# A change to a kernel

A Trainium2 kernel in raw Bass. Each change is traced through the code before it is run; then its result is given, and at the end why.

## The inputs

From the reference program:

~~~python
D_MODEL = 1024
BATCH = 1
SEQ = 256
DEPTH = 1
GRID_W = 64
EPS = 1e-6
GLA_HEADS = 4
GLA_DK = 64
GLA_DV = 128
GLA_RANK = 16
GLA_NORMALIZER = 16.0
GLA_CHUNK = 64
ATT_HEADS = 8
ATT_KV_HEADS = 2
ATT_DH = 64
Q_BLOCK = 128
ROPE_THETA = 10000.0
N_EXPERTS = 32
TOP_K = 4
D_FF = D_MODEL
SWIGLU_ALPHA = 1.702
SWIGLU_LIMIT = 7.0
EXPERT_BLOCK = 256
GLA_QK = GLA_HEADS * GLA_DK
GLA_V = GLA_HEADS * GLA_DV
ATT_Q = ATT_HEADS * ATT_DH
ATT_KV = ATT_KV_HEADS * ATT_DH
D_MIX = GLA_V + ATT_Q
IN_SPLITS = (GLA_QK, GLA_QK, GLA_V, GLA_V, GLA_RANK, GLA_RANK, ATT_Q, ATT_KV, ATT_KV)
D_IN = GLA_QK * 2 + GLA_V * 2 + GLA_RANK * 2 + ATT_Q + ATT_KV * 2
kernel_name = "hybrid_gla_axialgqa_moe_encoder"
_drawn_inputs = setup_inputs
def setup_inputs(seed: int = 0) -> dict:
    key = jax.random.key(seed)
    ks = jax.random.split(key, 20)
    f32 = jnp.float32
    L = DEPTH
    def nrm(k, shape, scale):
        return jax.random.normal(k, shape, f32) * scale
    def gain(k, shape):
        return 1.0 + 0.05 * jax.random.normal(k, shape, f32)
    return {
        "x": nrm(ks[0], (BATCH, SEQ, D_MODEL), 1.0),
        "mix_norm_g": gain(ks[1], (L, D_MODEL)),
        "w_in": nrm(ks[2], (L, D_MODEL, D_IN), D_MODEL ** -0.5),
        "w_gate_f": nrm(ks[3], (L, GLA_RANK, GLA_QK), GLA_RANK ** -0.5),
        "b_gate_f": nrm(ks[4], (L, GLA_QK), 0.1),
        "w_gate_b": nrm(ks[5], (L, GLA_RANK, GLA_QK), GLA_RANK ** -0.5),
        "b_gate_b": nrm(ks[6], (L, GLA_QK), 0.1),
        "gla_head_g": gain(ks[7], (L, GLA_DV)),
        "q_norm_g": gain(ks[8], (L, ATT_DH)),
        "k_norm_g": gain(ks[9], (L, ATT_DH)),
        "w_out": nrm(ks[10], (L, D_MIX, D_MODEL), D_MIX ** -0.5),
        "ffn_norm_g": gain(ks[11], (L, D_MODEL)),
        "w_router": nrm(ks[12], (L, D_MODEL, N_EXPERTS), D_MODEL ** -0.5),
        "b_router": nrm(ks[13], (L, N_EXPERTS), 0.01),
        "w1": nrm(ks[14], (L, N_EXPERTS, D_MODEL, 2 * D_FF), D_MODEL ** -0.5),
        "b1": nrm(ks[15], (L, N_EXPERTS, 2 * D_FF), 0.02),
        "w2": nrm(ks[16], (L, N_EXPERTS, D_FF, D_MODEL), D_FF ** -0.5),
        "b2": nrm(ks[17], (L, N_EXPERTS, D_MODEL), 0.02),
        "final_norm_g": gain(ks[18], (D_MODEL,)),
    }
def setup_inputs(seed=0):
    import zlib
    import numpy as np
    out = dict(_drawn_inputs(seed))
    spreads = {}
    factors = {'q_norm_g': 4.03, 'k_norm_g': 3.393, 'b1': 5.42, 'b2': 6.244}
    for name, (base, spread) in spreads.items():
        noise = np.random.default_rng([zlib.crc32(name.encode()), seed]).standard_normal(out[name].shape)
        drawn = base * np.exp(spread * noise) if base else spread * noise
        out[name] = __import__('jax').numpy.asarray(drawn.astype(out[name].dtype))
    for name, factor in factors.items():
        out[name] = (out[name] * factor).astype(out[name].dtype)
    return out
~~~

## The kernel

This version passes the check below. Parts that the changes do not touch are left out, as marked.

~~~python
from contextlib import ExitStack
import numpy as np
import concourse.bass as bass
from concourse import mybir
F32 = mybir.dt.float32
I32 = mybir.dt.int32
U32 = mybir.dt.uint32
BF16 = mybir.dt.bfloat16
ALU = mybir.AluOpType
ACT = mybir.ActivationFunctionType
AX = mybir.AxisListType
P = 128
SEQ = 256
TILES = SEQ // P
D = 1024
KD = D // P
EPS = 1e-6
GRID_W = 64
GLA_HEADS, DK, DV, RANK, CHUNK = 4, 64, 128, 16, 64
GLA_NORMALIZER = 16.0
CHUNKS = SEQ // CHUNK
HEADS, KV_HEADS, DH = 8, 2, 64
ROPE_THETA = 10000.0
EXPERTS, TOP_K, FF = 32, 4, 1024
ALPHA, LIMIT = 1.702, 7.0
GLA_QK, GLA_V, ATT_Q, ATT_KV = GLA_HEADS * DK, GLA_HEADS * DV, HEADS * DH, KV_HEADS * DH
C_GQ = 0
C_GK = C_GQ + GLA_QK
C_GV = C_GK + GLA_QK
C_GR = C_GV + GLA_V
C_ZG = C_GR + GLA_V
C_AQ = C_ZG + 2 * RANK
C_AK = C_AQ + ATT_Q
C_AV = C_AK + ATT_KV
D_IN = C_AV + ATT_KV
CAP = 64
GROUPS = P // CAP
ROUNDS = SEQ // CAP
FG = FF // GROUPS
SUB = FG // P
SLOTS = 16
SLOT = 2048
B1_ROWS = (32, 64)
FIN_G_ROW = 96
WORK = 14080
EARLY = 4
EARLY_AT = 37
PEELED = EARLY_AT + EARLY + SLOTS
W1_CHUNKS = KD
W2_CHUNKS = SUB
PER_EXPERT = W1_CHUNKS + W2_CHUNKS
UNROLL = 4
PER_BODY = UNROLL * PER_EXPERT
assert PER_BODY % SLOTS == 0 and EXPERTS % UNROLL == 0 and GROUPS * 1024 == SLOT
LOADS_PER_BODY = PER_BODY // SLOTS
assert all(c % PER_EXPERT for c in range(EARLY_AT, EARLY_AT + EARLY))
TABLE = ROUNDS * EXPERTS + UNROLL
ATT_PAIRS = HEADS // KV_HEADS
PARTS = 3
def shape_constants():
    p = np.arange(P)
    ident = np.eye(P)
    iota = np.tile(np.arange(CAP), (P, GROUPS))
    before = (p[:, None] < p[None, :]) * 1.0
    ones = np.ones((P, P))
    keep = np.tile((np.arange(2 * SEQ) % CHUNK != 0) * 1.0, (P, 1))
    half = DH // 4
    inv = ROPE_THETA ** (-np.arange(half, dtype=np.float32) / np.float32(half))
    token = np.arange(TILES)[None, :] * P + p[:, None]
    ang = np.stack([token // GRID_W, token % GRID_W], -1)[..., None].astype(np.float32) * inv.astype(np.float32)
    cos = np.cos(ang.astype(np.float32))
    sin = np.sin(ang.astype(np.float32))
    cos = np.stack([cos, cos], 3).reshape(P, TILES * DH)
    sin = np.stack([-sin, sin], 3).reshape(P, TILES * DH)
    return {
        "c_keep": [ident, iota, before, ones],
        "c_front": [keep, cos, sin],
    }
def encoder_layer(nc, x, w_in, w_out, w_router, w1, b1, w2, b2, gate_w, columns, rows, final_g,
                  c_keep, c_front, later, split, out):
    ctx = ExitStack()
    with ctx:
        def sb(name, shape, dt=F32):
            return ctx.enter_context(nc.sbuf_tensor(name, shape, dt))[tuple(slice(None) for _ in shape)]
        def sem(name):
            return ctx.enter_context(nc.semaphore(name))
        ring = sb("ring", [P, SLOTS * SLOT])
        h = sb("h", [P, TILES, D])
        tok = sb("tok", [P, TILES, D])
        ckeep = sb("ckeep", [P, 4 * P])
        ident, iota, before, ones = (ckeep[:, i * P:(i + 1) * P] for i in range(4))
        biases = sb("biases", [P, D])
        b2_sb = biases[0:EXPERTS, :]
        b1_sb = [biases[r:r + GROUPS, :] for r in B1_ROWS]
        split_sb = sb("split_sb", [P, P])
        wr_sb = sb("wr_sb", [P, KD, EXPERTS])
        col = sb("col", [P, 2 * KD + 4])
        mix_g, ffn_g, gate_b = col[:, 0:KD], col[:, KD:2 * KD], col[:, 2 * KD:2 * KD + 4]
        later_sb = sb("later_sb", [P, CHUNK], I32)
        stat = sb("stat", [P, 144])
        extra = sb("extra", [1, 4], I32)
        fin_g = biases[FIN_G_ROW:FIN_G_ROW + 1, :]
        work = sb("work", [P, WORK])
        class Carve:
            def __init__(self, base, start=0):
                self.base, self.at = base, start
# ... lines 107 to 124 left out
        QK = ATT_Q + ATT_KV
# ... lines 126 to 152 left out
        kk = decayed(4, 7, CHUNK)
        assert decayed.at <= 10 * SLOT
        w_in_sb = ring[:, 0:KD * D_IN].rearrange("p (k n) -> p k n", n=D_IN)
        w_out_att = ring[:, 12 * SLOT:14 * SLOT].rearrange("p (k n) -> p k n", n=D)
        w_out_gla = ring[:, 14 * SLOT:16 * SLOT].rearrange("p (k n) -> p k n", n=D)
        early = [work[:, KD * SEQ + i * SLOT:KD * SEQ + (i + 1) * SLOT] for i in range(EARLY)]
        back = Carve(work)
# ... lines 160 to 169 left out
        gate_t = back(TILES, TABLE)
# ... lines 171 to 183 left out
        hidT = back(SUB, P)
        part0 = back(TILES * D // 2).bitcast(BF16).rearrange("p (t d) -> p t d", d=D)
        gateT = back(SEQ)
        res = back(D // GROUPS)
        reuse = Carve(work, at_glu)
        left = reuse(TILES, D)
        assert back.at <= WORK
        parts12 = tok.bitcast(BF16).rearrange("p t (i d) -> p t i d", i=PARTS - 1)
        parts = [[part0[:, t, :]] + [parts12[:, t, i, :] for i in range(PARTS - 1)] for t in range(TILES)]
        bank = [ctx.enter_context(nc.psum_tensor(f"bank{i}", [P, 512], F32))[:, :] for i in range(8)]
        names = """x0_in x1_in ident_in col_in const_in w_out_att_in w_out_gla_in fin_g_in fin_g_ps stored
            sq_done var_done rstd_done xT_ps xT_v xT_a diag_done rms_ps rms_sb pass1 pass2 pass3
            zg_sb gqk_sb raw_sb raw_sq hvar_done hrstd_done rope_done wr_done
            gates_ps gates_sb gabs gln arg_done exp_done gla_ready kk_done
# ... lines 198 to 203 left out
            onehot_ready gathered xg_ready glu_ready sig_ready hid_ready combined
            gated_ready gatedT_ps gatedT_sb hidT_ps hidT_sb res_ready chunk_used
            y_done y_gained ysq ysum var3 rstd3 fin_a fin_v
            dve_step pool_step""".split()
        S = type("Semaphores", (), {n: sem(n) for n in names})
        win_in = [sem(f"win_in{k}") for k in range(KD)]
        slot_in = [sem(f"slot_in{s}") for s in range(SLOTS)]
        early_in = [sem(f"early_in{s}") for s in range(EARLY)]
        b1_in = [sem(f"b1_in{i}") for i in range(2)]
        Y = (0, 1, 3, 4)
        PAIR_BANKS = ((5, 2), (6, 7))
        block = ctx.enter_context(nc.Block())
        def slot_of(c):
            return (c - EARLY) % SLOTS
        def first_slot_of(c):
            return c % SLOTS
        def slot(s):
            return ring[:, s * SLOT:(s + 1) * SLOT]
        def by_half(chunk):
            return chunk.rearrange("p (j n) -> p j n", n=D)
        @block.sync
        def _(sp):
# ... lines 226 to 232 left out
                    sp.dma_start(cfront, c_front).then_inc(S.const_in, 16)
                    sp.dma_start(row, rows).then_inc(S.const_in, 16)
                    sp.dma_start(wg[0:2 * RANK, :], gate_w).then_inc(S.const_in, 16)
            sp.dma_start(later_sb, later).then_inc(S.const_in, 16)
            sp.dma_start(wr_sb, w_router.rearrange("p (k e) -> p k e", e=EXPERTS)).then_inc(S.const_in, 16)
            for r in B1_ROWS:
                sp.dma_start(split_sb[r:r + GROUPS, :], split).then_inc(S.const_in, 16)
            sp.dma_start(b2_sb, b2).then_inc(S.const_in, 16)
            sp.dma_start(fin_g, final_g).then_inc(S.fin_g_in, 16)
            def load_b1(n, e):
                sp.dma_start(b1_sb[n % 2].rearrange("j (g f) -> j g f", g=2),
                             b1[e].rearrange("(g j f) -> j g f", g=2, j=GROUPS)).then_inc(b1_in[n % 2], 16)
            load_b1(0, 0)
            load_b1(1, 1)
            for kv in range(KV_HEADS):
                sp.dma_start(w_out_att[kv * DH:(kv + 1) * DH, :, :],
                             w_out[GLA_V + kv * 4 * DH:GLA_V + (kv + 1) * 4 * DH, :].rearrange("(b p) n -> p b n", p=DH))\
                    .then_inc(S.w_out_att_in, 16)
            sp.dma_start(w_out_gla, w_out[0:GLA_V, :].rearrange("(k p) n -> p k n", p=P)).then_inc(S.w_out_gla_in, 16)
            def load(to, loaded, e, r):
                if r < W1_CHUNKS:
                    sp.dma_start(to, w1[e, r * P:(r + 1) * P, :]).then_inc(loaded, 16)
                else:
                    s = r - W1_CHUNKS
                    sp.dma_start(by_half(to), w2[e].rearrange("(j s p) n -> s p j n", j=GROUPS, p=P)[s]).then_inc(loaded, 16)
            def first_ring(s):
                load(slot(s), slot_in[s], s // PER_EXPERT, s % PER_EXPERT)
            def load_early(i):
                load(early[i], early_in[i], (EARLY_AT + i) // PER_EXPERT, (EARLY_AT + i) % PER_EXPERT)
# ... lines 262 to 280 left out
            def refill(it, used, e):
                c = SLOTS + used
                q, r = divmod(c, PER_EXPERT)
                if r == 0:
                    sp.wait_ge(S.chunk_used, it * PER_BODY + ((q - 2) * PER_EXPERT + W1_CHUNKS))
                    load_b1(q, e)
                sp.wait_ge(S.chunk_used, it * PER_BODY + (used + 1))
                load(slot(slot_of(c)), slot_in[slot_of(c)], e, r)
            def refill_first(c, s, behind):
                q, r = divmod(c, PER_EXPERT)
                sp.wait_ge(S.chunk_used, c - behind + 1)
                if r == 0:
                    sp.wait_ge(S.chunk_used, (q - 2) * PER_EXPERT + W1_CHUNKS)
                    load_b1(q, q)
                load(slot(s), slot_in[s], q, r)
            for c in range(SLOTS, EARLY_AT):
                refill_first(c, first_slot_of(c), SLOTS)
# ... lines 298 to 305 left out
            last = rounds * bodies + whole
            for used in range(start, (bodies - whole) * PER_BODY - SLOTS):
                refill(last, used, whole * UNROLL + (SLOTS + used) // PER_EXPERT)
            for t in range(TILES):
                for nb in range(2):
                    cols = slice(nb * 512, (nb + 1) * 512)
                    sp.wait_ge((S.fin_a, S.fin_v)[nb], t + 1)
# ... lines 313 to 315 left out
        def _(pool):
# ... lines 317 to 319 left out
            def rsqrt(to, of, n):
                return pool.tensor_tensor(to, of, minus_half[:, 0:n], ALU.pow)
            for t in range(TILES):
                pool.wait_ge(S.var_done, t + 1)
                rsqrt(stat[:, 4 + t:5 + t], stat[:, 2 + t:3 + t], 1).then_inc(S.rstd_done, 1)
            pool.wait_ge(S.const_in, 16 * 8)
            pool.wait_ge(S.col_in, 16)
            pool.tensor_tensor(wr_sb, wr_sb, ffn_g.rearrange("p (k o) -> p k o", o=1).broadcast_to([P, KD, EXPERTS]), ALU.mult)\
                .then_inc(S.wr_done, 1)
            pool.wait_ge(S.hvar_done, 1)
            rsqrt(stat[:, 28:48], stat[:, 8:28], 20).then_inc(S.hrstd_done, 1)
            pool.wait_ge(S.swish_ps, TILES)
            sg8 = sg.rearrange("p t (h d) -> p (t h) d", d=DV)
# ... lines 333 to 350 left out
        def _(act):
# ... lines 352 to 395 left out
            def weights_out(i):
                act.wait_ge(S.probT_ps, i + 1)
                if i >= 1:
                    act.wait_ge(S.attT_ps, i)
                nc.scalar.activation(probT[:, 0, :], bank[PAIR_BANKS[i % 2][0]][:, :], ACT.Copy).then_inc(S.probT_a, 1)
            def gla_scores(pair):
                act.wait_ge(S.mix_ps, pair + 1)
                nc.scalar.activation(mix[2 * pair], bank[3][:, :], ACT.Copy).then_inc(S.mix_a, 1)
# ... lines 404 to 421 left out
                nc.scalar.activation(turned[:, 4 + 2 * j:6 + 2 * j, :], bank[j][:, :].rearrange("p (b t) -> p b t", t=SEQ),
                                     ACT.Copy).then_inc(S.attT_sb, 1)
            act.wait_ge(S.ogla_ps, 1)
            for t in range(TILES):
                nc.scalar.activation(tok[:, t, 0:GLA_V], bank[3 + t][:, :], ACT.Square).then_inc(S.ogla_sq, 1)
            act.wait_ge(S.glaT_ps, 2)
            nc.scalar.activation(turned[:, 0:4, P:SEQ], bank[2][:, :].rearrange("p (k t) -> p k t", t=P),
# ... lines 429 to 450 left out
            def expert(n):
                act.wait_ge(S.glu_ready, n + 1)
                nc.scalar.activation(sig, glu, ACT.Sigmoid, scale=ALPHA).then_inc(S.sig_ready, 1)
                act.wait_ge(S.hidT_ps, n + 1)
                nc.scalar.activation(hidT, bank[5][:, :].rearrange("p (s q) -> p s q", q=P), ACT.Copy)\
                    .then_inc(S.hidT_sb, 1)
                act.wait_ge(S.gatedT_ps, n + 1)
                nc.scalar.activation(gatedT, bank[7][:, 0:SEQ].rearrange("p (t q) -> p t q", q=P), ACT.Copy)\
                    .then_inc(S.gatedT_sb, 1)
                act.wait_ge(S.chunk_used, (n + 1) * PER_EXPERT)
                nc.scalar.activation(res, bank[2][:, :], ACT.Copy).then_inc(S.res_ready, 1)
            for n in range(UNROLL):
                expert(n)
            bodies = EXPERTS // UNROLL
# ... lines 465 to 479 left out
        def _(dve):
            steps = [0]
            def step(ins):
                steps[0] += 1
                ins.then_inc(S.dve_step, 1)
                dve.wait_ge(S.dve_step, steps[0])
            def mean_eps(out_, in_, n):
                return nc.vector.tensor_scalar(out_, in_, 1.0 / n, EPS, ALU.mult, ALU.add)
# ... lines 488 to 500 left out
            for t in range(TILES):
                last = nc.vector.tensor_scalar(diag[:, t * P:(t + 1) * P], ident, stat[:, 4 + t:5 + t], None, ALU.mult)
            last.then_inc(S.diag_done, 1)
            dve.wait_ge(S.const_in, 16 * 8)
            for i, g in enumerate((q_g, k_g)):
                scale = DH ** -0.5 if i == 0 else 1.0
                for t in range(TILES):
# ... lines 508 to 513 left out
                            sin[:, t, :].rearrange("p (a f d) -> p a f d", a=2, f=2)[:, :, f, :], scale,
                            gs[:, :, 1 - f, :], ALU.mult, ALU.mult)
            step(last)
            dve.wait_ge(S.pass1, 1)
            dve.wait_ge(S.rms_sb, 1)
            nc.vector.tensor_tensor(zg[0:2 * RANK, :], bank[2][0:2 * RANK, 0:SEQ], rms[0:2 * RANK, :], ALU.mult).then_inc(S.zg_sb, 1)
            rms2 = rms.rearrange("p (o t) -> p o t", o=1).broadcast_to([P, 2, SEQ])
# ... lines 521 to 529 left out
            NH = HEADS + KV_HEADS
# ... lines 531 to 537 left out
            def chunked(buf, direction):
                return buf[:, 2 * direction:2 * direction + 2, :].rearrange("p g (c i) -> p (g c) i", i=CHUNK)
# ... lines 540 to 573 left out
            def pairs(buf, d):
                return buf[:, 2 * d:2 * d + 2, :].rearrange("p g t -> p (g t)")
# ... lines 576 to 593 left out
            def carry(d, to, of, c):
                return nc.vector.tensor_tensor(kk[:, 2 * d:2 * d + 2, to, :], kk[:, 2 * d:2 * d + 2, of, :],
                                               dec4[:, d, :, c:c + 1].broadcast_to([P, 2, CHUNK]), ALU.mult)
# ... lines 597 to 624 left out
            def weights_out(i):
                dve.wait_ge(S.probT_ps, i + 1)
                if i >= 1:
                    dve.wait_ge(S.attT_ps, i)
                nc.vector.tensor_copy(probT[:, 1, :], bank[PAIR_BANKS[i % 2][1]][:, :]).then_inc(S.probT_v, 1)
# ... lines 630 to 674 left out
            def turned_out(t):
                dve.wait_ge(S.hT_ps, 2 * t + 1)
                nc.vector.tensor_copy(turned[:, 0:4, t * P:(t + 1) * P], bank[(0, 7)[t]][:, :].rearrange("p (k t) -> p k t", t=P))\
                    .then_inc(S.hT_v, 1)
# ... lines 679 to 728 left out
            def tables():
                dve.wait_ge(S.wexp_done, TILES)
                step(nc.vector.tensor_tensor(weight, weight, chosen, ALU.mult))
                step(nc.vector.tensor_reduce(stat[:, 8:10], weight, AX.X, ALU.add))
                step(nc.vector.reciprocal(stat[:, 10:12], stat[:, 8:10]))
                step(nc.vector.memset(gate_t, 0.0))
                for t in range(TILES):
                    for r in range(ROUNDS):
                        last = nc.vector.tensor_scalar(gate_t[:, t, r * EXPERTS:(r + 1) * EXPERTS], weight[:, t, :],
                                                       stat[:, 10 + t:11 + t], None, ALU.mult)
                last.then_inc(S.tables_done, 1)
                dve.wait_ge(S.tables_done, 1)
            def later_rounds():
                for r in range(1, ROUNDS):
                    last = nc.vector.tensor_scalar(rank_t[:, :, r * EXPERTS:(r + 1) * EXPERTS], rank, -1.0 - CAP * r, None, ALU.add)
                step(last)
                dve.wait_ge(S.count_ps, 1)
                step(nc.vector.tensor_reduce(stat[0:1, 12:13], bank[1][0:1, 0:EXPERTS], AX.X, ALU.max))
                for r in range(1, ROUNDS):
                    last = nc.vector.tensor_scalar(stat[0:1, 12 + r:13 + r], stat[0:1, 12:13], CAP * r + 0.5, None, ALU.is_gt)
                step(last)
                step(nc.vector.tensor_reduce(stat[0:1, 16:17], stat[0:1, 13:12 + ROUNDS], AX.X, ALU.add))
                nc.vector.tensor_copy(extra[0:1, 0:1], stat[0:1, 16:17]).then_inc(S.extra_done, 1)
            def gather_mask(n):
                for t in range(TILES):
                    last = nc.vector.tensor_scalar(onehot[:, t, :], iota[:, 0:CAP], rank_t[:, t, bass.ds(n, 1)], None,
                                                   ALU.is_equal)
                last.then_inc(S.onehot_ready, 1)
            def gathered_out(n):
                dve.wait_ge(S.gathered, n + 1)
                nc.vector.tensor_tensor(xg.rearrange("p (k c) -> p k c", c=CAP), bank[6][:, :].rearrange("p (k c) -> p k c", c=CAP),
                                        ffn_g.rearrange("p (k o) -> p k o", o=1).broadcast_to([P, KD, CAP]), ALU.mult)\
                    .then_inc(S.xg_ready, 1)
            def expert(n):
                dve.wait_ge(S.gatedT_ps, n)
                for t in range(TILES):
                    last = nc.vector.tensor_scalar(gated[:, t, :], iota, rank_t[:, t, bass.ds(n, 1)],
                                                   gate_t[:, t, bass.ds(n, 1)], ALU.is_equal, ALU.mult)
                last.then_inc(S.gated_ready, 1)
                dve.wait_ge(S.gathered, n + 1)
                gather_mask(n + 1)
                dve.wait_ge(S.chunk_used, n * PER_EXPERT + W1_CHUNKS)
                nc.vector.tensor_scalar(glu, bank[2][:, :], LIMIT, None, ALU.min).then_inc(S.glu_ready, 1)
                nc.vector.tensor_scalar(lin, bank[5][:, :], LIMIT, -LIMIT, ALU.min, ALU.max).then_inc(S.dve_step, 1)
                dve.wait_ge(S.dve_step, n * 2 + (base + 1))
                nc.vector.scalar_tensor_tensor(lin, lin, 1.0, glu, ALU.add, ALU.mult).then_inc(S.dve_step, 1)
                dve.wait_ge(S.dve_step, n * 2 + (base + 2))
                dve.wait_ge(S.sig_ready, n + 1)
                nc.vector.tensor_tensor(lin, lin, sig, ALU.mult).then_inc(S.hid_ready, 1)
                gathered_out(n + 1)
            gather_mask(0)
            tables()
            gathered_out(0)
            later_rounds()
            dve.wait_ge(S.gateT_ps, 1)
            nc.vector.tensor_copy(gateT[0:EXPERTS, :], bank[7][0:EXPERTS, 0:SEQ]).then_inc(S.gateT_sb, 1)
            base = steps[0]
            for n in range(UNROLL):
                expert(n)
# ... lines 788 to 797 left out
                                            h[:, t, nb * 512:(nb + 1) * 512], ALU.add).then_inc(S.y_done, 1)
            for t in range(TILES):
                if t == 0:
                    dve.wait_ge(S.fin_g_ps, 1)
                dve.wait_ge(S.y_done, 2 * t + 2)
                for nb in range(2):
                    cols = slice(nb * 512, (nb + 1) * 512)
                    last = nc.vector.tensor_tensor(tok[:, t, cols], h[:, t, cols], bank[5 + nb][:, :], ALU.mult)
                last.then_inc(S.y_gained, 1)
                dve.wait_ge(S.ysq, 2 * t + 2)
                nc.vector.tensor_tensor(stat[:, t:t + 1], stat[:, 8 + 2 * t:9 + 2 * t], stat[:, 9 + 2 * t:10 + 2 * t], ALU.add)\
# ... lines 809 to 817 left out
        def _(pe):
# ... lines 819 to 830 left out
            def xT(k, t=None):
                return turned[:, k, :] if t is None else turned[:, k, t * P:(t + 1) * P]
# ... lines 833 to 836 left out
                def put(o, l, r, first):
                    return mm(o, l, r, start=a and first, stop=z, skip_group_check=True)
# ... lines 839 to 853 left out
            def gates():
                pe.wait_ge(S.zg_sb, 1)
                pe.wait_ge(S.gqk_sb, 2)
                pe.wait_ge(S.const_in, 16 * 8)
                for g in range(4):
                    last = mm(bank[g // 2][:, (g % 2) * SEQ:(g % 2 + 1) * SEQ], wg[0:2 * RANK, g * P:(g + 1) * P],
                              zg[0:2 * RANK, :], start=True, stop=True)
                last.then_inc(S.gates_ps, 1)
# ... lines 862 to 916 left out
            OFF_DIAGONAL = ((0, 0, 64, 1, 0, 0), (0, 0, 128, 2, 0, 1), (0, 0, 128, 3, 0, 5), (1, 0, 64, 3, 0, 4),
                            (1, 64, 64, 2, 1, 4), (1, 0, 128, 1, 1, 2), (1, 0, 128, 0, 1, 5), (0, 64, 64, 0, 1, 0))
            def head_rows(odd):
                return slice(odd * DK, (odd + 1) * DK)
            def chunk_of(buf, odd, d, pair, c):
                return buf[head_rows(odd), 2 * d + pair, c * CHUNK:(c + 1) * CHUNK]
            def place(odd, st, lo, n, i):
                return bank[3 + odd][lo:lo + n, st * SEQ + i * CHUNK:st * SEQ + (i + 1) * CHUNK]
# ... lines 925 to 982 left out
            def turn_h(t):
                for half, b in enumerate(((0, 1), (7, 4))[t]):
                    pe.wait_ge(S.h_done, 2 * t + half + 1)
                    for k in range(4):
                        kb = half * 4 + k
                        last = nc.tensor.transpose(bank[b][:, k * P:(k + 1) * P], h[:, t, kb * P:(kb + 1) * P], ident)
                    last.then_inc(S.hT_ps, 1)
            def router(t):
                for k in range(KD):
                    if k % 4 == 0:
                        pe.wait_ge((S.hT_v, S.hT_a)[k // 4], t + 1)
                    last = mm(bank[6][:, t * EXPERTS:(t + 1) * EXPERTS], xT(k, t), wr_sb[:, k, :], start=k == 0, stop=k == KD - 1)
                return last
# ... lines 996 to 1014 left out
                        last = mm(bank[Y[2 * t + nb]][:, :], xT(k, t), w_out_gla[:, k, nb * 512:(nb + 1) * 512],
                                  start=False, stop=k == 3, skip_group_check=True)
                last.then_inc(S.h_ps, 1)
            def split_of(n):
                return split_sb[B1_ROWS[n]:B1_ROWS[n] + GROUPS, :]
            def start_hidden(g, q):
                mm(bank[(2, 5)[g]][:, :], split_of(q % 2), b1_sb[q % 2][:, g * FG:(g + 1) * FG], start=True, stop=False,
                   skip_group_check=True)
            pe.wait_ge(S.wr_done, 1)
            router(0)
            turn_h(1)
            pe.wait_ge(b1_in[0], 16)
            start_hidden(1, 0)
            last = router(1)
            last.then_inc(S.logit_ps, 1)
            start_hidden(0, 0)
            pe.wait_ge(S.count_masks, 2)
            pe.wait_ge(S.chosen_done, 1)
            mm(bank[0][:, 0:EXPERTS], before_b, chosen[:, 0, :], start=True, stop=True)
# ... lines 1034 to 1037 left out
            def turn_gates():
                pe.wait_ge(S.tables_done, 1)
                for t in range(TILES):
                    last = nc.tensor.transpose(bank[7][0:EXPERTS, t * P:(t + 1) * P], gate_t[:, t, 0:EXPERTS], ident)
                last.then_inc(S.gateT_ps, 1)
            def start_row(i):
                t, nb = divmod(i, 2)
                if i == 0:
                    pe.wait_ge(S.gateT_sb, 1)
                    pe.wait_ge(S.extra_done, 1)
                mm(bank[Y[i]][:, :], gateT[0:EXPERTS, t * P:(t + 1) * P], b2_sb[:, nb * 512:(nb + 1) * 512],
                   start=True, stop=False, skip_group_check=True)
            def gather(n):
                pe.wait_ge(S.onehot_ready, n + 1)
                pe.wait_ge(S.xg_ready, n)
                for k in range(KD):
                    for i in range(PARTS):
                        for t in range(TILES):
                            last = mm(bank[6][:, k * CAP:(k + 1) * CAP], parts[t][i][:, k * P:(k + 1) * P], onehot[:, t, :],
                                      start=i == 0 and t == 0, stop=i == PARTS - 1 and t == TILES - 1)
                last.then_inc(S.gathered, 1)
            def combine(i, stop=False):
                t, j = divmod(i, 2)
                last = mm(bank[Y[i]][:, :], gatedT[j * CAP:(j + 1) * CAP, t, :], res[j * CAP:(j + 1) * CAP, :],
                          start=False, stop=stop, skip_group_check=True)
                if j == 1:
                    last.then_inc(S.combined, 1)
            def loaded(q, r, it):
                c = q * PER_EXPERT + r
                first = isinstance(it, int)
                if first and c < EARLY_AT:
                    pe.wait_ge(slot_in[first_slot_of(c)], (c // SLOTS + 1) * 16)
                    return slot(first_slot_of(c))
                if first and c < EARLY_AT + EARLY:
                    pe.wait_ge(early_in[c - EARLY_AT], 16)
                    return early[c - EARLY_AT]
                pe.wait_ge(slot_in[slot_of(c)], (it * LOADS_PER_BODY + ((c - EARLY) // SLOTS + 1)) * 16)
                return slot(slot_of(c))
            def expert(n, q, it, first=False, second=False):
                if not first:
                    pe.wait_ge(b1_in[q % 2], (it * (UNROLL // 2) + (q // 2 + 1)) * 16)
                    start_hidden(1, q)
                    pe.wait_ge(S.res_ready, n)
                    start_hidden(0, q)
                pe.wait_ge(S.xg_ready, n + 1)
                for k in range(W1_CHUNKS):
                    chunk = loaded(q, k, it)
                    for j in range(GROUPS):
                        for g in range(2):
                            last = mm(bank[(2, 5)[g]][j * CAP:(j + 1) * CAP, :], xg[:, k * CAP:(k + 1) * CAP],
                                      chunk[:, g * FF + j * FG:g * FF + (j + 1) * FG], start=False, stop=k == KD - 1,
                                      skip_group_check=True)
                    last.then_inc(S.chunk_used, 1)
                    if second and k % 2 == 0:
                        start_row(k // 2)
                    if not first and k % 2 == 1:
                        combine(k // 2)
                gather(n + 1)
                pe.wait_ge(S.hid_ready, n + 1)
                for s in range(SUB):
                    last = nc.tensor.transpose(bank[5][:, s * P:(s + 1) * P], lin[:, s * P:(s + 1) * P], ident)
                last.then_inc(S.hidT_ps, 1)
                pe.wait_ge(S.gated_ready, n + 1)
                if first:
                    pe.wait_ge(S.gateT_sb, 1)
                else:
                    pe.wait_ge(S.gatedT_sb, n)
                for t in range(TILES):
                    last = nc.tensor.transpose(bank[7][:, t * P:(t + 1) * P], gated[:, t, :], ident)
                last.then_inc(S.gatedT_ps, 1)
                pe.wait_ge(S.hidT_sb, n + 1)
                for s in range(W2_CHUNKS):
                    chunk = by_half(loaded(q, W1_CHUNKS + s, it))
                    for half in range(GROUPS):
                        for j in range(GROUPS):
                            last = mm(bank[2][j * CAP:(j + 1) * CAP, :], hidT[:, s, half * CAP:(half + 1) * CAP],
                                      chunk[:, half, j * 512:(j + 1) * 512], start=s == 0 and half == 0,
                                      stop=s == SUB - 1 and half == GROUPS - 1, skip_group_check=True)
                    last.then_inc(S.chunk_used, 1)
# ... lines 1117 to 1128 left out
            pe.wait_ge(S.res_ready, rounds * EXPERTS + EXPERTS)
            for i in range(4):
                combine(i, stop=True)
            pe.wait_ge(S.fin_g_in, 16)
            pe.wait_ge(S.xg_ready, rounds * EXPERTS + (EXPERTS + 1))
            for nb in range(2):
                last = mm(bank[5 + nb][:, :], ones[FIN_G_ROW:FIN_G_ROW + 1, :], fin_g[:, nb * 512:(nb + 1) * 512],
                          start=True, stop=True)
            last.then_inc(S.fin_g_ps, 1)
def kernel(x, mix_norm_g, w_in, w_gate_f, b_gate_f, w_gate_b, b_gate_b, gla_head_g, q_norm_g, k_norm_g,
           w_out, ffn_norm_g, w_router, b_router, w1, b1, w2, b2, final_norm_g):
    import concourse.bacc as bacc
    from concourse.bass_utils import run_bass_kernel_spmd
    def by_partition(v):
        return np.asarray(v).reshape(-1, P).T
    gate_w = np.zeros((2 * RANK, 2 * GLA_QK), np.float32)
    gate_w[0:RANK, 0:GLA_QK] = np.asarray(w_gate_f)[0]
    gate_w[RANK:, GLA_QK:] = np.asarray(w_gate_b)[0]
    columns = np.concatenate([by_partition(v) for v in (mix_norm_g, ffn_norm_g, b_gate_f, b_gate_b)], 1)
    rows = np.concatenate([np.asarray(v).reshape(-1) for v in (q_norm_g, k_norm_g, gla_head_g, b_router)])
    consts = {k: np.concatenate(v, 1).astype(np.float32) for k, v in shape_constants().items()}
    i = np.arange(P)
    arrays = {
        "x": np.asarray(x)[0],
        "w_in": np.asarray(w_in)[0],
        "w_out": np.asarray(w_out)[0],
        "w_router": np.asarray(w_router)[0].reshape(KD, P, EXPERTS).transpose(1, 0, 2).reshape(P, KD * EXPERTS),
        "w1": np.asarray(w1)[0],
        "b1": np.asarray(b1)[0],
        "w2": np.asarray(w2)[0],
        "b2": np.asarray(b2)[0],
        "gate_w": gate_w,
        "columns": columns,
        "rows": np.broadcast_to(rows, (P, rows.size)),
        "final_g": np.asarray(final_norm_g)[None, :],
        "c_keep": consts["c_keep"],
        "c_front": consts["c_front"],
        "later": ((i % CHUNK)[:, None] > np.arange(CHUNK)[None, :]).astype(np.int32),
        "split": (i[None, :] // CAP == np.arange(GROUPS)[:, None]).astype(np.float32),
    }
    nc = bacc.Bacc("TRN2", target_bir_lowering=False, num_devices=1)
    feeds, aps = {}, {}
    for name, a in arrays.items():
        a = np.ascontiguousarray(a)
        feeds[f"in_{name}_dram"] = a
        aps[name] = nc.dram_tensor(f"in_{name}_dram", a.shape, mybir.dt.from_np(a.dtype), kind="ExternalInput").ap()
    aps["out"] = nc.dram_tensor("out_dram", (SEQ, D), F32, kind="ExternalOutput").ap()
    encoder_layer(nc, **aps)
    r = run_bass_kernel_spmd(nc, [feeds], core_ids=[0])
    return r.results[0]["out_dram"].reshape(1, SEQ, D)
~~~

## The check

Each version is built for the chip and then run in the instruction-level simulator with its race detector on. The run must end, and the outputs must be finite and agree with the reference within bounds. A version can fail by a data race, a semaphore race, a deadlock, NaN or inf, wrong values, a read of memory that it has not written, or a refusal by the build. The simulator fills memory that was never written with NaN and refuses most reads of bytes that still belong to an earlier tile. The race detector takes semaphore waits and drains, with what follows from them, as order. Queue order serves between TensorE's matmuls and transposes, except in the row-tile case below; on another engine it does not order a compute instruction's write after an earlier compute instruction's read, whatever the distance. It also counts as data races, when nothing orders them, two engines on one PSUM bank and 32-partition quadrant, reads included; two matmuls from different row tiles of one tiling mode into one bank and quadrant; and two Pool instructions in which different Q7 cores both read or both write the same 16 partitions, the cores being counted from each operand's start partition. A wait on an engine's compute instruction covers its earlier compute instructions. Most reads of SBUF or PSUM bytes last written under another tensor's name are refused, padding included.

## Change 1, to the kernel above

~~~diff
--- before.py
+++ after.py
@@ -22,6 +22,7 @@
 HEADS, KV_HEADS, DH = 8, 2, 64
 ROPE_THETA = 10000.0
 EXPERTS, TOP_K, FF = 32, 4, 1024
+PARTS = 3
 ALPHA, LIMIT = 1.702, 7.0
 GLA_QK, GLA_V, ATT_Q, ATT_KV = GLA_HEADS * DK, GLA_HEADS * DV, HEADS * DH, KV_HEADS * DH
 C_GQ = 0
@@ -40,8 +41,7 @@
 SUB = FG // P
 SLOTS = 16
 SLOT = 2048
-B1_ROWS = (32, 64)
-FIN_G_ROW = 96
+B_ROWS = PARTS * EXPERTS
 WORK = 14080
 EARLY = 4
 EARLY_AT = 37
@@ -56,7 +56,6 @@
 assert all(c % PER_EXPERT for c in range(EARLY_AT, EARLY_AT + EARLY))
 TABLE = ROUNDS * EXPERTS + UNROLL
 ATT_PAIRS = HEADS // KV_HEADS
-PARTS = 3
 def shape_constants():
     p = np.arange(P)
     ident = np.eye(P)
@@ -90,16 +89,16 @@
         ckeep = sb("ckeep", [P, 4 * P])
         ident, iota, before, ones = (ckeep[:, i * P:(i + 1) * P] for i in range(4))
         biases = sb("biases", [P, D])
-        b2_sb = biases[0:EXPERTS, :]
-        b1_sb = [biases[r:r + GROUPS, :] for r in B1_ROWS]
-        split_sb = sb("split_sb", [P, P])
+        b1_parts = biases[0:B_ROWS, :].bitcast(BF16)
+        b2_sb = biases[B_ROWS:P, :]
+        sel_t = sb("sel_t", [P, TABLE])[0:B_ROWS, :]
+        sel = sb("sel", [P, CAP], BF16)[0:B_ROWS, :]
         wr_sb = sb("wr_sb", [P, KD, EXPERTS])
         col = sb("col", [P, 2 * KD + 4])
         mix_g, ffn_g, gate_b = col[:, 0:KD], col[:, KD:2 * KD], col[:, 2 * KD:2 * KD + 4]
         later_sb = sb("later_sb", [P, CHUNK], I32)
         stat = sb("stat", [P, 144])
         extra = sb("extra", [1, 4], I32)
-        fin_g = biases[FIN_G_ROW:FIN_G_ROW + 1, :]
         work = sb("work", [P, WORK])
         class Carve:
             def __init__(self, base, start=0):
@@ -153,6 +152,7 @@
         kk = decayed(4, 7, CHUNK)
         assert decayed.at <= 10 * SLOT
         w_in_sb = ring[:, 0:KD * D_IN].rearrange("p (k n) -> p k n", n=D_IN)
+        fin_g = ring[:, 0:D]
         w_out_att = ring[:, 12 * SLOT:14 * SLOT].rearrange("p (k n) -> p k n", n=D)
         w_out_gla = ring[:, 14 * SLOT:16 * SLOT].rearrange("p (k n) -> p k n", n=D)
         early = [work[:, KD * SEQ + i * SLOT:KD * SEQ + (i + 1) * SLOT] for i in range(EARLY)]
@@ -188,10 +188,11 @@
         reuse = Carve(work, at_glu)
         left = reuse(TILES, D)
         assert back.at <= WORK
+        b1_wide = tok.rearrange("p t d -> p (t d)")
         parts12 = tok.bitcast(BF16).rearrange("p t (i d) -> p t i d", i=PARTS - 1)
         parts = [[part0[:, t, :]] + [parts12[:, t, i, :] for i in range(PARTS - 1)] for t in range(TILES)]
         bank = [ctx.enter_context(nc.psum_tensor(f"bank{i}", [P, 512], F32))[:, :] for i in range(8)]
-        names = """x0_in x1_in ident_in col_in const_in w_out_att_in w_out_gla_in fin_g_in fin_g_ps stored
+        names = """x0_in x1_in ident_in col_in const_in w_out_att_in w_out_gla_in fin_g_in b1_in b2_in stored
             sq_done var_done rstd_done xT_ps xT_v xT_a diag_done rms_ps rms_sb pass1 pass2 pass3
             zg_sb gqk_sb raw_sb raw_sq hvar_done hrstd_done rope_done wr_done
             gates_ps gates_sb gabs gln arg_done exp_done gla_ready kk_done
@@ -204,12 +205,11 @@
             onehot_ready gathered xg_ready glu_ready sig_ready hid_ready combined
             gated_ready gatedT_ps gatedT_sb hidT_ps hidT_sb res_ready chunk_used
             y_done y_gained ysq ysum var3 rstd3 fin_a fin_v
-            dve_step pool_step""".split()
+            dve_step pool_step b1_split sel_table sel_ready""".split()
         S = type("Semaphores", (), {n: sem(n) for n in names})
         win_in = [sem(f"win_in{k}") for k in range(KD)]
         slot_in = [sem(f"slot_in{s}") for s in range(SLOTS)]
         early_in = [sem(f"early_in{s}") for s in range(EARLY)]
-        b1_in = [sem(f"b1_in{i}") for i in range(2)]
         Y = (0, 1, 3, 4)
         PAIR_BANKS = ((5, 2), (6, 7))
         block = ctx.enter_context(nc.Block())
@@ -233,17 +233,12 @@
                     sp.dma_start(cfront, c_front).then_inc(S.const_in, 16)
                     sp.dma_start(row, rows).then_inc(S.const_in, 16)
                     sp.dma_start(wg[0:2 * RANK, :], gate_w).then_inc(S.const_in, 16)
+                if k == 3:
+                    for i in range(PARTS):
+                        sp.dma_start(b1_wide[i * EXPERTS:(i + 1) * EXPERTS, :], b1).then_inc(S.b1_in, 16)
             sp.dma_start(later_sb, later).then_inc(S.const_in, 16)
             sp.dma_start(wr_sb, w_router.rearrange("p (k e) -> p k e", e=EXPERTS)).then_inc(S.const_in, 16)
-            for r in B1_ROWS:
-                sp.dma_start(split_sb[r:r + GROUPS, :], split).then_inc(S.const_in, 16)
-            sp.dma_start(b2_sb, b2).then_inc(S.const_in, 16)
-            sp.dma_start(fin_g, final_g).then_inc(S.fin_g_in, 16)
-            def load_b1(n, e):
-                sp.dma_start(b1_sb[n % 2].rearrange("j (g f) -> j g f", g=2),
-                             b1[e].rearrange("(g j f) -> j g f", g=2, j=GROUPS)).then_inc(b1_in[n % 2], 16)
-            load_b1(0, 0)
-            load_b1(1, 1)
+            sp.dma_start(b2_sb, b2).then_inc(S.b2_in, 16)
             for kv in range(KV_HEADS):
                 sp.dma_start(w_out_att[kv * DH:(kv + 1) * DH, :, :],
                              w_out[GLA_V + kv * 4 * DH:GLA_V + (kv + 1) * 4 * DH, :].rearrange("(b p) n -> p b n", p=DH))\
@@ -281,17 +276,11 @@
             def refill(it, used, e):
                 c = SLOTS + used
                 q, r = divmod(c, PER_EXPERT)
-                if r == 0:
-                    sp.wait_ge(S.chunk_used, it * PER_BODY + ((q - 2) * PER_EXPERT + W1_CHUNKS))
-                    load_b1(q, e)
                 sp.wait_ge(S.chunk_used, it * PER_BODY + (used + 1))
                 load(slot(slot_of(c)), slot_in[slot_of(c)], e, r)
             def refill_first(c, s, behind):
                 q, r = divmod(c, PER_EXPERT)
                 sp.wait_ge(S.chunk_used, c - behind + 1)
-                if r == 0:
-                    sp.wait_ge(S.chunk_used, (q - 2) * PER_EXPERT + W1_CHUNKS)
-                    load_b1(q, q)
                 load(slot(s), slot_in[s], q, r)
             for c in range(SLOTS, EARLY_AT):
                 refill_first(c, first_slot_of(c), SLOTS)
@@ -306,6 +295,10 @@
             last = rounds * bodies + whole
             for used in range(start, (bodies - whole) * PER_BODY - SLOTS):
                 refill(last, used, whole * UNROLL + (SLOTS + used) // PER_EXPERT)
+            final_first = (EXPERTS - 1) * PER_EXPERT
+            assert slot_of(final_first) == 0
+            sp.wait_ge(S.chunk_used, last * PER_BODY + (final_first - whole * PER_BODY + 1))
+            sp.dma_start(fin_g, final_g.broadcast_to([P, D])).then_inc(S.fin_g_in, 16)
             for t in range(TILES):
                 for nb in range(2):
                     cols = slice(nb * 512, (nb + 1) * 512)
@@ -322,10 +315,39 @@
             for t in range(TILES):
                 pool.wait_ge(S.var_done, t + 1)
                 rsqrt(stat[:, 4 + t:5 + t], stat[:, 2 + t:3 + t], 1).then_inc(S.rstd_done, 1)
-            pool.wait_ge(S.const_in, 16 * 8)
+            pool.wait_ge(S.const_in, 16 * 5)
             pool.wait_ge(S.col_in, 16)
             pool.tensor_tensor(wr_sb, wr_sb, ffn_g.rearrange("p (k o) -> p k o", o=1).broadcast_to([P, KD, EXPERTS]), ALU.mult)\
                 .then_inc(S.wr_done, 1)
+            pool.wait_ge(S.ident_in, 16)
+            pool.tensor_tensor(sel_t[:, 0:EXPERTS], ident[0:B_ROWS, 0:EXPERTS], ident[0:B_ROWS, EXPERTS:2 * EXPERTS], ALU.add)\
+                .then_inc(S.pool_step, 1)
+            pool.wait_ge(S.pool_step, 2)
+            pool.tensor_tensor(sel_t[:, 0:EXPERTS], sel_t[:, 0:EXPERTS], ident[0:B_ROWS, 2 * EXPERTS:3 * EXPERTS], ALU.add)\
+                .then_inc(S.pool_step, 1)
+            pool.wait_ge(S.pool_step, 3)
+            for r in range(1, ROUNDS):
+                pool.tensor_copy(sel_t[:, r * EXPERTS:(r + 1) * EXPERTS], sel_t[:, 0:EXPERTS]).then_inc(S.sel_table, 1)
+            pool.tensor_copy(sel_t[:, ROUNDS * EXPERTS:TABLE], sel_t[:, 0:TABLE - ROUNDS * EXPERTS]).then_inc(S.sel_table, 1)
+            def rest_of(i):
+                rows_ = slice(i * EXPERTS, (i + 1) * EXPERTS)
+                return pool.tensor_tensor(b1_wide[rows_, :], b1_wide[rows_, :], b1_parts[rows_, :], ALU.subtract)
+            def part_of(i):
+                rows_ = slice(i * EXPERTS, (i + 1) * EXPERTS)
+                return pool.tensor_copy(b1_parts[rows_, :], b1_wide[rows_, :])
+            pool.wait_ge(S.b1_in, 16 * PARTS)
+            for i in range(PARTS):
+                part_of(i).then_inc(S.b1_split, 1)
+            pool.wait_ge(S.b1_split, PARTS)
+            for i in range(1, PARTS):
+                rest_of(i).then_inc(S.b1_split, 1)
+            pool.wait_ge(S.b1_split, 2 * PARTS - 1)
+            for i in range(1, PARTS):
+                part_of(i).then_inc(S.b1_split, 1)
+            pool.wait_ge(S.b1_split, 3 * PARTS - 2)
+            rest_of(PARTS - 1).then_inc(S.b1_split, 1)
+            pool.wait_ge(S.b1_split, 3 * PARTS - 1)
+            part_of(PARTS - 1).then_inc(S.b1_split, 1)
             pool.wait_ge(S.hvar_done, 1)
             rsqrt(stat[:, 28:48], stat[:, 8:28], 20).then_inc(S.hrstd_done, 1)
             pool.wait_ge(S.swish_ps, TILES)
@@ -422,6 +444,7 @@
                 nc.scalar.activation(turned[:, 4 + 2 * j:6 + 2 * j, :], bank[j][:, :].rearrange("p (b t) -> p b t", t=SEQ),
                                      ACT.Copy).then_inc(S.attT_sb, 1)
             act.wait_ge(S.ogla_ps, 1)
+            act.wait_ge(S.b1_split, 3 * PARTS)
             for t in range(TILES):
                 nc.scalar.activation(tok[:, t, 0:GLA_V], bank[3 + t][:, :], ACT.Square).then_inc(S.ogla_sq, 1)
             act.wait_ge(S.glaT_ps, 2)
@@ -458,7 +481,7 @@
                 nc.scalar.activation(gatedT, bank[7][:, 0:SEQ].rearrange("p (t q) -> p t q", q=P), ACT.Copy)\
                     .then_inc(S.gatedT_sb, 1)
                 act.wait_ge(S.chunk_used, (n + 1) * PER_EXPERT)
-                nc.scalar.activation(res, bank[2][:, :], ACT.Copy).then_inc(S.res_ready, 1)
+                nc.scalar.activation(res, bank[6][:, :], ACT.Copy).then_inc(S.res_ready, 1)
             for n in range(UNROLL):
                 expert(n)
             bodies = EXPERTS // UNROLL
@@ -501,7 +524,7 @@
             for t in range(TILES):
                 last = nc.vector.tensor_scalar(diag[:, t * P:(t + 1) * P], ident, stat[:, 4 + t:5 + t], None, ALU.mult)
             last.then_inc(S.diag_done, 1)
-            dve.wait_ge(S.const_in, 16 * 8)
+            dve.wait_ge(S.const_in, 16 * 5)
             for i, g in enumerate((q_g, k_g)):
                 scale = DH ** -0.5 if i == 0 else 1.0
                 for t in range(TILES):
@@ -754,6 +777,9 @@
                     last = nc.vector.tensor_scalar(onehot[:, t, :], iota[:, 0:CAP], rank_t[:, t, bass.ds(n, 1)], None,
                                                    ALU.is_equal)
                 last.then_inc(S.onehot_ready, 1)
+            def bias_select(n):
+                nc.vector.tensor_scalar(sel, ones[0:B_ROWS, 0:CAP], sel_t[:, bass.ds(n, 1)], None, ALU.mult)\
+                    .then_inc(S.sel_ready, 1)
             def gathered_out(n):
                 dve.wait_ge(S.gathered, n + 1)
                 nc.vector.tensor_tensor(xg.rearrange("p (k c) -> p k c", c=CAP), bank[6][:, :].rearrange("p (k c) -> p k c", c=CAP),
@@ -776,12 +802,15 @@
                 dve.wait_ge(S.sig_ready, n + 1)
                 nc.vector.tensor_tensor(lin, lin, sig, ALU.mult).then_inc(S.hid_ready, 1)
                 gathered_out(n + 1)
+                bias_select(n + 1)
             gather_mask(0)
+            dve.wait_ge(S.sel_table, ROUNDS)
+            bias_select(0)
             tables()
             gathered_out(0)
             later_rounds()
             dve.wait_ge(S.gateT_ps, 1)
-            nc.vector.tensor_copy(gateT[0:EXPERTS, :], bank[7][0:EXPERTS, 0:SEQ]).then_inc(S.gateT_sb, 1)
+            nc.vector.tensor_copy(gateT[B_ROWS:P, :], bank[7][B_ROWS:P, 0:SEQ]).then_inc(S.gateT_sb, 1)
             base = steps[0]
             for n in range(UNROLL):
                 expert(n)
@@ -798,11 +827,11 @@
                                             h[:, t, nb * 512:(nb + 1) * 512], ALU.add).then_inc(S.y_done, 1)
             for t in range(TILES):
                 if t == 0:
-                    dve.wait_ge(S.fin_g_ps, 1)
+                    dve.wait_ge(S.fin_g_in, 16)
                 dve.wait_ge(S.y_done, 2 * t + 2)
                 for nb in range(2):
                     cols = slice(nb * 512, (nb + 1) * 512)
-                    last = nc.vector.tensor_tensor(tok[:, t, cols], h[:, t, cols], bank[5 + nb][:, :], ALU.mult)
+                    last = nc.vector.tensor_tensor(tok[:, t, cols], h[:, t, cols], fin_g[:, cols], ALU.mult)
                 last.then_inc(S.y_gained, 1)
                 dve.wait_ge(S.ysq, 2 * t + 2)
                 nc.vector.tensor_tensor(stat[:, t:t + 1], stat[:, 8 + 2 * t:9 + 2 * t], stat[:, 9 + 2 * t:10 + 2 * t], ALU.add)\
@@ -854,7 +883,7 @@
             def gates():
                 pe.wait_ge(S.zg_sb, 1)
                 pe.wait_ge(S.gqk_sb, 2)
-                pe.wait_ge(S.const_in, 16 * 8)
+                pe.wait_ge(S.const_in, 16 * 5)
                 for g in range(4):
                     last = mm(bank[g // 2][:, (g % 2) * SEQ:(g % 2 + 1) * SEQ], wg[0:2 * RANK, g * P:(g + 1) * P],
                               zg[0:2 * RANK, :], start=True, stop=True)
@@ -1015,19 +1044,17 @@
                         last = mm(bank[Y[2 * t + nb]][:, :], xT(k, t), w_out_gla[:, k, nb * 512:(nb + 1) * 512],
                                   start=False, stop=k == 3, skip_group_check=True)
                 last.then_inc(S.h_ps, 1)
-            def split_of(n):
-                return split_sb[B1_ROWS[n]:B1_ROWS[n] + GROUPS, :]
-            def start_hidden(g, q):
-                mm(bank[(2, 5)[g]][:, :], split_of(q % 2), b1_sb[q % 2][:, g * FG:(g + 1) * FG], start=True, stop=False,
-                   skip_group_check=True)
+            def start_hidden(n):
+                pe.wait_ge(S.sel_ready, n + 1)
+                for g in range(2):
+                    for j in range(GROUPS):
+                        mm(bank[(2, 5)[g]][j * CAP:(j + 1) * CAP, :], sel, b1_parts[:, g * FF + j * FG:g * FF + (j + 1) * FG],
+                           start=True, stop=False, skip_group_check=True)
             pe.wait_ge(S.wr_done, 1)
             router(0)
             turn_h(1)
-            pe.wait_ge(b1_in[0], 16)
-            start_hidden(1, 0)
             last = router(1)
             last.then_inc(S.logit_ps, 1)
-            start_hidden(0, 0)
             pe.wait_ge(S.count_masks, 2)
             pe.wait_ge(S.chosen_done, 1)
             mm(bank[0][:, 0:EXPERTS], before_b, chosen[:, 0, :], start=True, stop=True)
@@ -1038,18 +1065,21 @@
             def turn_gates():
                 pe.wait_ge(S.tables_done, 1)
                 for t in range(TILES):
-                    last = nc.tensor.transpose(bank[7][0:EXPERTS, t * P:(t + 1) * P], gate_t[:, t, 0:EXPERTS], ident)
+                    last = nc.tensor.transpose(bank[7][:, t * P:(t + 1) * P], gate_t[:, t, 0:P], ident)
                 last.then_inc(S.gateT_ps, 1)
             def start_row(i):
                 t, nb = divmod(i, 2)
                 if i == 0:
                     pe.wait_ge(S.gateT_sb, 1)
                     pe.wait_ge(S.extra_done, 1)
-                mm(bank[Y[i]][:, :], gateT[0:EXPERTS, t * P:(t + 1) * P], b2_sb[:, nb * 512:(nb + 1) * 512],
+                    pe.wait_ge(S.b2_in, 16)
+                mm(bank[Y[i]][:, :], gateT[B_ROWS:P, t * P:(t + 1) * P], b2_sb[:, nb * 512:(nb + 1) * 512],
                    start=True, stop=False, skip_group_check=True)
             def gather(n):
                 pe.wait_ge(S.onehot_ready, n + 1)
                 pe.wait_ge(S.xg_ready, n)
+                if not isinstance(n, int) or n >= 2:
+                    pe.wait_ge(S.res_ready, n - 1)
                 for k in range(KD):
                     for i in range(PARTS):
                         for t in range(TILES):
@@ -1074,11 +1104,7 @@
                 pe.wait_ge(slot_in[slot_of(c)], (it * LOADS_PER_BODY + ((c - EARLY) // SLOTS + 1)) * 16)
                 return slot(slot_of(c))
             def expert(n, q, it, first=False, second=False):
-                if not first:
-                    pe.wait_ge(b1_in[q % 2], (it * (UNROLL // 2) + (q // 2 + 1)) * 16)
-                    start_hidden(1, q)
-                    pe.wait_ge(S.res_ready, n)
-                    start_hidden(0, q)
+                start_hidden(n)
                 pe.wait_ge(S.xg_ready, n + 1)
                 for k in range(W1_CHUNKS):
                     chunk = loaded(q, k, it)
@@ -1090,9 +1116,11 @@
                     last.then_inc(S.chunk_used, 1)
                     if second and k % 2 == 0:
                         start_row(k // 2)
-                    if not first and k % 2 == 1:
-                        combine(k // 2)
                 gather(n + 1)
+                if not first:
+                    pe.wait_ge(S.res_ready, n)
+                    for i in range(4):
+                        combine(i)
                 pe.wait_ge(S.hid_ready, n + 1)
                 for s in range(SUB):
                     last = nc.tensor.transpose(bank[5][:, s * P:(s + 1) * P], lin[:, s * P:(s + 1) * P], ident)
@@ -1106,11 +1134,12 @@
                     last = nc.tensor.transpose(bank[7][:, t * P:(t + 1) * P], gated[:, t, :], ident)
                 last.then_inc(S.gatedT_ps, 1)
                 pe.wait_ge(S.hidT_sb, n + 1)
+                pe.wait_ge(S.xg_ready, n + 2)
                 for s in range(W2_CHUNKS):
                     chunk = by_half(loaded(q, W1_CHUNKS + s, it))
                     for half in range(GROUPS):
                         for j in range(GROUPS):
-                            last = mm(bank[2][j * CAP:(j + 1) * CAP, :], hidT[:, s, half * CAP:(half + 1) * CAP],
+                            last = mm(bank[6][j * CAP:(j + 1) * CAP, :], hidT[:, s, half * CAP:(half + 1) * CAP],
                                       chunk[:, half, j * 512:(j + 1) * 512], start=s == 0 and half == 0,
                                       stop=s == SUB - 1 and half == GROUPS - 1, skip_group_check=True)
                     last.then_inc(S.chunk_used, 1)
@@ -1129,12 +1158,6 @@
             pe.wait_ge(S.res_ready, rounds * EXPERTS + EXPERTS)
             for i in range(4):
                 combine(i, stop=True)
-            pe.wait_ge(S.fin_g_in, 16)
-            pe.wait_ge(S.xg_ready, rounds * EXPERTS + (EXPERTS + 1))
-            for nb in range(2):
-                last = mm(bank[5 + nb][:, :], ones[FIN_G_ROW:FIN_G_ROW + 1, :], fin_g[:, nb * 512:(nb + 1) * 512],
-                          start=True, stop=True)
-            last.then_inc(S.fin_g_ps, 1)
 def kernel(x, mix_norm_g, w_in, w_gate_f, b_gate_f, w_gate_b, b_gate_b, gla_head_g, q_norm_g, k_norm_g,
            w_out, ffn_norm_g, w_router, b_router, w1, b1, w2, b2, final_norm_g):
     import concourse.bacc as bacc
~~~

### Trace

**Step 1. Hunks.**
- `PARTS` moves up; `B_ROWS = 96` replaces `B1_ROWS` and `FIN_G_ROW`.
- `biases` rows 0..95 become bf16 `b1_parts` [96, 2048]; `b2_sb` becomes rows 96..127; new `sel_t` [96, 132] and `sel` [96, 64] bf16.
- `fin_g` moves to `ring[:, 0:D]`; `b1_wide` aliases `tok`.
- New semaphores `b1_in`, `b2_in`, `b1_split`, `sel_table`, `sel_ready`; `fin_g_ps` goes.
- SP: three `b1` loads; `const_in` loses three loads; `load_b1` goes; late `fin_g` load.
- Pool: wait `16 * 5`; builds `sel_t`; splits `b1`.
- ACT: waits `b1_split` 9; `res` comes from bank 6.
- DVE: `bias_select`; `gateT` rows 96..127; final gain from SBUF.
- PE: new `start_hidden`; 128-wide gate transposes; `gather` waits `res_ready`; `combine` moves behind `gather`; W2 goes to bank 6; the `fin_g` matmuls go.

**Step 2. Does `const_in` still count?** Before: `cfront`, `row`, `wg`, `later_sb`, `wr_sb`, two `split` loads and `b2` make 8. Three leave, so 5 remain, and the three printed waits read `16 * 5`. The `b2` load is awaited in `start_row` by `pe.wait_ge(S.b2_in, 16)`. The counts agree.

**Step 3. The `b1` split.** `b1` is [32, 2048] and each load fills 32 rows of `b1_wide`; `b1_in` is awaited at 48, the full count. `b1_split` runs 3, 5, 7, 8, 9. Pool waits at 3, 5, 7, 8 and ACT at 9, each the total issued so far. Row block i ends as the i-th bf16 remainder, so the three blocks sum to `b1`. All operands of each instruction start at partition 32·i, and Pool works in SBUF only. ACT's write of `tok` follows the wait at 9. Other early users of `tok` lie in lines left out.

**Step 4. `sel_t` and `sel`.** Row p of the three `ident` slices sums to 1 at column p mod 32. The copies fill columns 32..127 and 128..131, four increments, matching `dve.wait_ge(S.sel_table, ROUNDS)`. The waits `pool_step` 2 and 3 presume one earlier increment in lines 317 to 319, which are left out. Could `bias_select(n + 1)` overwrite `sel` while `start_hidden(n)` reads it? DVE has already passed `chunk_used >= n * PER_EXPERT + W1_CHUNKS`, raised by later matmuls, so the read is over. The last index is at most 128, below 132.

**Step 5. `start_hidden(n)` on banks 2 and 5.** Each matmul is [96, 64]ᵀ × [96, 512] with `start=True` onto partitions 0..63 or 64..127. The Trainium skill, "PSUM — Partial Sum Buffer", says a first matmul clears bits only in the quadrants it writes, so j = 1 leaves j = 0 alone. DVE's reads of banks 2 and 5 in expert n−1 precede `bias_select(n)`, which raises `sel_ready` to n+1. ACT's read of bank 5 is covered by PE's `hidT_sb` wait. For n = 0 the call now comes later than before. These accesses are ordered.

**Step 6. Gates and `fin_g`.** Columns 96..127 of `gate_t` are the r = 3 copy of the same gates, so rows 96..127 of `gateT` match `b2_sb`. Both operands of `start_row` begin at partition 96. The "TensorE: Matmul & The Clock Gate" page of the Trainium skill lists 96 among the tile positions; what the builder does there is not printed. `slot_of(372) = 368 % 16 = 0`, so the assert holds. SP waits until chunk 372 is used, the last chunk 383 sits in slot 11, and slot 0 is free for `fin_g`.

**Step 7. Bank 6, trip n = 0.** It now holds both the gather and the W2 result. PE runs `gather(1)` into bank 6, later waits `xg_ready >= 2`, which DVE's `gathered_out(1)` raises after reading bank 6. W2(0) then writes bank 6 and brings `chunk_used` to 12. ACT waits 12, copies bank 6 to `res`, and raises `res_ready` to 1. That trip is ordered.

**Step 8. Bank 6, trip n = 1.** PE calls `gather(2)`, which waits `res_ready >= n - 1` with its own n = 2, so 1. That is ACT's copy of expert 0, the last reader of bank 6. In general `gather(m)` sits in expert m−1 and needs the copy of expert m−2, value m−1. The suspicion of an off-by-one closes. For the final `gather`, the same formula holds. ACT's rewrite of `res` for expert n waits on W2(n), which follows `combine` in PE order.

**Step 9. Which waits did the moved `combine` have?** `combine(i)` in expert n reads `res` and `gatedT` of expert n−1. `res` is covered by `pe.wait_ge(S.res_ready, n)`. ACT copies `gatedT` before `res` in its `expert`, so the same wait covers it. ACT rewrites `gatedT` after `gatedT_ps >= n + 1`, raised by transposes issued after `combine`. In expert 1 all four `start_row` calls come before the first `combine`. The data order holds.

**Step 10. Row tiles around `combine`.** The four calls are now back to back. i = 0 uses rows 0..63 into bank 0, i = 1 rows 64..127 into bank 1, i = 2 rows 0..63 into bank 3, i = 3 rows 64..127 into bank 4. Different row tiles go to different banks, and each bank keeps its row tile from expert to expert. `start_row` is a 32-row tile at row 96, another tiling mode than the 64-row `combine`. Between them lie chunk 7, `gather(2)` and semaphore waits, though none on `start_row` itself. The stated rule concerns one tiling mode. The turn_gates transposes, W2 and `gather` use 128 rows. `start_hidden` uses 96 rows from partition 0, the same start row as the W1 matmuls after it. Among these matmuls no two row tiles of one mode meet in a bank.

**Step 11. Can the new waits form a cycle?** `xg_ready >= n + 2` needs `gathered_out(n + 1)`, which needs `gather(n + 1)`, already issued, and `sig_ready`, which ACT raises once it has finished expert n−1. That needs W2(n−1), done. `sel_ready >= n + 1` comes from DVE's expert n−1, whose waits PE met earlier. `gather(n + 1)` waits `res_ready >= n`, and ACT's copy needs only `chunk_used >= 12n`. DVE's `glu` write for expert n follows W1(n) and so PE's `hid_ready` wait, behind the sigmoid's read. No cycle arises.

**Step 12. The tail.** The removed `xg_ready` wait guarded only the removed matmuls. DVE's write of `tok` follows `y_done`, behind the last `combine`, hence behind the last `gather` reading `parts12`. `h` and `fin_g` both start at partition 0. SBUF grows by 528 + 128 − 512 bytes. The unused `split` input is harmless to the data.

**Step 13. Weighing.** No printed line gives a fault that is certain. The riskiest new access is `gather(n + 1)` writing bank 6 over ACT's copy into `res`, closed by `pe.wait_ge(S.res_ready, n - 1)`, with W2 closed by `pe.wait_ge(S.xg_ready, n + 2)`. Remaining doubts are the `pool_step` counts in unprinted lines, where two added increments could shift later waits into a semaphore race, and the operands at partition 96. On the printed lines the version is expected to pass.

Verdict before the run: it passes the check (chance of passing: 62 in 100).

### Result

The version failed with a data race.

~~~text
RaceCondition: Serialization hazard (Pool instruction with Q7 core 2 reading SBUF partitions 32-47 then Pool instruction with Q7 core 0 reading SBUF partitions 32-47): the earlier instruction is Pool instruction #15 and engine Pool is only synchronized with Pool instructions through #11 when the current instruction issues; two Q7 cores both reading, or both writing, the same 16 SBUF partitions at the same time can corrupt data and hang the Pool engine (seen on trn2 hardware). Make the Pool engine wait for the earlier instruction's completion before it issues the current one.
Earlier instruction:
I-809 :  PL TensorCopy out=[dt.float32@sel_t_set+128:[[132, 96], [1, 4]]] in=[dt.float32@sel_t_set:[[132, 96], [1, 4]]]  update:S[sel_table]++1
Current instruction:
I-812 :  PL TensorCopy out=[dt.bfloat16@biases_set+65536:[[2048, 32], [1, 2048]]] in=[dt.float32@tok_set+65536:[[2048, 32], [1, 2048]]]  update:S[b1_split]++1
~~~

## Trying a fix

The message names two Pool reads of partitions 32-47. Instruction #15 (I-809) is the last `sel_t` copy, columns 0..3 into 128..131 over 96 partitions from 0, so core 2 reads 32-47. I-812 is `part_of(1)`: offset 65536 is row 32 times 2048, so core 0 reads them. Pool waited on its own work only through #11, the second add; the `b1_in` wait orders DMAs only. The new `part_of` loop set it off. Pool must wait for all four `sel_table` increments before the split, where one wait covers blocks 1 and 2. The same slip follows the split: the last `part_of` reads partitions 64-79 with core 0, while the `rsqrt` of `stat[:, 8:28]` reads them with core 4, with only `hvar_done` awaited.

~~~diff
--- before.py
+++ after.py
@@ -336,4 +336,5 @@
                 rows_ = slice(i * EXPERTS, (i + 1) * EXPERTS)
                 return pool.tensor_copy(b1_parts[rows_, :], b1_wide[rows_, :])
+            pool.wait_ge(S.sel_table, ROUNDS)
             pool.wait_ge(S.b1_in, 16 * PARTS)
             for i in range(PARTS):
@@ -349,4 +350,5 @@
             pool.wait_ge(S.b1_split, 3 * PARTS - 1)
             part_of(PARTS - 1).then_inc(S.b1_split, 1)
+            pool.wait_ge(S.b1_split, 3 * PARTS)
             pool.wait_ge(S.hvar_done, 1)
             rsqrt(stat[:, 28:48], stat[:, 8:28], 20).then_inc(S.hrstd_done, 1)
~~~

`sel_table` reaches 3 + 1 = 4 before the split, and `b1_split` reaches 3 + 2 + 2 + 1 + 1 = 9 before the full-height `rsqrt`, so both changes of core meet completed work. Both waits count increments issued earlier on Pool, so they add no cycle and no space. The remaining risk is a fault hidden behind this one: a `pool_step` count in left-out lines, the operands at partition 96, or bank 6. Passing is more likely than not. Chance of passing: 73 in 100.

The patched version passed the check.

The run confirms that the data race is gone with both waits in. It does not show that the second one was needed; the rule on cores asks for it. The patched version was not run on a chip. The patch cures the fault and keeps the whole change. It gives up any overlap of the `sel_t` copies with `part_of(0)`, which needed no wait because its cores match, and of the last `part_of` with the `rsqrt`.

## Why change 1 failed

The deciding rule comes from the check: different Q7 cores must not both read, or both write, the same 16 partitions unordered, and the cores are counted from each operand's start partition. Before the change, the printed Pool instructions all started at partition 0, so each partition kept its core. The message says that the overlap can corrupt data and hang Pool on trn2. The Trainium skill, "GPSIMD Engine Reference", agrees that consecutive Pool instructions are no barrier between cores.

The trace in hindsight. Step 3 stopped short at "All operands of each instruction start at partition 32·i, and Pool works in SBUF only." The sentence is true of the split, but the step treated agreement within one instruction as enough and never compared the core numbering with that of the neighbouring Pool instructions, before the split or after it. Step 4 counted the `sel_table` increments for DVE's wait but did not ask whether Pool waits on them. Step 3 likewise placed the wait at 9 on ACT and did not ask whether Pool needs it.

The check's rule on Q7 cores was stated, and the slices and the waits between them were printed.

The counts in steps 2, 3, 6 and 12 hold on recount. Step 13's "No printed line gives a fault that is certain" is false. It also named `gather(n + 1)` on bank 6 as the riskiest new access, while the unordered accesses were on Pool. Its two doubts, the `pool_step` counts and the operands at partition 96, concern lines that the patched version keeps unchanged, and it passed.

To carry over. When a change adds or moves a Pool instruction, number its cores from each operand's start partition and compare them with those of every earlier Pool instruction that is not ordered before it by a wait or an explicit drain, and do the same for the Pool instructions that follow. Where different cores both read or both write the same 16 partitions, Pool needs a wait or an explicit drain that orders the earlier instruction's completion first, directly or through another engine's wait, even for two reads of different tensors.
